# A change to a kernel

A Trainium2 kernel in Tile for eight cores. Each change is traced through the code before it is run; then its result is given, and at the end why.

## The inputs

From the reference program:

~~~python
D_MODEL = 1024
BATCH = 1
SEQ = 256
DEPTH = 2
DEC_BATCH = 1
DEC_SEQ = 256
PAST_LEN = 128
GRID_W = 64
N_HEADS = 8
N_KV_HEADS = 2
HEAD_DIM = 64
ATTN_W = N_HEADS * HEAD_DIM
KV_W = N_KV_HEADS * HEAD_DIM
ROPE_THETA = 10000.0
Q_BLOCK = 128
POOL_WINDOWS = (2, 4, 8, 16)
POOL_GROUP = 64
POOL_W = POOL_GROUP * len(POOL_WINDOWS)
CONV_W = 256
CONV_K = 31
N_BRANCH = 3
PROJ_W = ATTN_W + 2 * KV_W + POOL_W + 2 * CONV_W + N_BRANCH * D_MODEL
D_FF = 2816
N_EXPERTS = 8
TOP_K = 2
D_FF_EXPERT = 1408
N_DENSE = (DEPTH + 1) // 2
N_MOE = DEPTH // 2
ALPHA = (2 * DEPTH) ** 0.25
BETA = (8 * DEPTH) ** -0.25
LN_EPS = 1e-5
RMS_EPS = 1e-6
kernel_name = "hybrid_gated_encoder_two_batches"
~~~

The reference program's inputs, by name, type and shape, before any split over the cores:

~~~text
x_prompt: bfloat16 [1, 256, 1024]
x_sample: bfloat16 [1, 256, 1024]
w_in: bfloat16 [2, 1024, 4608]
b_gate: bfloat16 [2, 3072]
q_norm_g: bfloat16 [2, 64]
k_norm_g: bfloat16 [2, 64]
w_attn_out: bfloat16 [2, 512, 1024]
w_pool_mix: bfloat16 [2, 4, 64, 64]
pool_scale: bfloat16 [2, 256]
w_pool_out: bfloat16 [2, 256, 1024]
w_dw: bfloat16 [2, 31, 256]
b_dw: bfloat16 [2, 256]
conv_ln_g: bfloat16 [2, 256]
conv_ln_b: bfloat16 [2, 256]
w_conv_out: bfloat16 [2, 256, 1024]
w_out: bfloat16 [2, 1024, 1024]
ln1_g: bfloat16 [2, 1024]
ln1_b: bfloat16 [2, 1024]
w_ff_gate: bfloat16 [1, 1024, 2816]
w_ff_up: bfloat16 [1, 1024, 2816]
w_ff_down: bfloat16 [1, 2816, 1024]
w_router: bfloat16 [1, 1024, 8]
b_router: bfloat16 [1, 8]
w_e_gate: bfloat16 [1, 8, 1024, 1408]
w_e_up: bfloat16 [1, 8, 1024, 1408]
w_e_down: bfloat16 [1, 8, 1408, 1024]
ln2_g: bfloat16 [2, 1024]
ln2_b: bfloat16 [2, 1024]
~~~

## The kernel

This version passes the check below. Parts that the changes do not touch are left out, as marked.

~~~python
import math
import numpy as np
import ml_dtypes
import concourse.bass as bass
from concourse import mybir
BF = mybir.dt.bfloat16
F32 = mybir.dt.float32
I32 = mybir.dt.int32
AF = mybir.ActivationFunctionType
ALU = mybir.AluOpType
AX = mybir.AxisListType
ALL = ("core_a", "core_b", "hbm")
# ... lines 13 to 23 left out
        "w_e_up": (None, ALL, None, None),
        "w_e_down": (None, ALL, None, None),
        "b_gate": (None, ALL),
    }
def _dump(tc, name, ap):
    pass
def _consts():
    ident = np.eye(128)
    c = np.zeros((128, 7, 128))
    c[:, 0] = ident
# ... lines 34 to 40 stand in the diff
    fc[:, 1] = ((np.arange(128)[:, None] % 64) == (np.arange(128)[None, :] % 64)) / 1024.0
    rope = np.zeros((8, 128, 3, 2, 64))
    n_freq = 16
    inv = 10000.0 ** (-np.arange(n_freq) / n_freq)
    def tab(pos):
        row = (pos // 64)[:, None] * inv
        col = (pos % 64)[:, None] * inv
        cos = np.concatenate([np.cos(row), np.cos(row), np.cos(col), np.cos(col)], 1)
        sin = np.concatenate([-np.sin(row), np.sin(row), -np.sin(col), np.sin(col)], 1)
        return cos, sin
    band = np.zeros((8, 128, 4, 64))
    edge = np.zeros((8, 128, 2))
    for r in range(8):
        t0 = 64 * (r % 4)
        cq, sq = tab(t0 + np.arange(64))
        rope[r, :64, 0, 0], rope[r, :64, 0, 1] = cq, sq
        rope[r, 64:, 0, 0], rope[r, 64:, 0, 1] = cq, sq
        for h in range(2):
            ck, sk = tab(128 * h + np.arange(128))
# ... lines 60 to 72 left out
    return c.astype(bf16), rope.astype(bf16), band.astype(np.float32), edge.astype(np.float32), fc
def kernel(tc, ins, outs):
    nc = tc.nc
    V, S, P, T, SP = nc.vector, nc.scalar, nc.gpsimd, nc.tensor, nc.sync
# ... lines 77 to 80 left out
    with (
        tc.sbuf_pool(name="cpool", bufs=1) as cp,
        tc.sbuf_pool(name="wpool", bufs=1) as wp,
        tc.sbuf_pool(name="xpool", bufs=2) as xp,
# ... lines 85 to 87 left out
    ):
        def psum(dt=F32, n=None):
            n = n or (512 if dt == F32 else 1024)
            return pp.tile([128, n], dt, name="ps", tag="ps")
# ... lines 92 to 94 left out
        S.activation(out=tdum[:], in_=aug[:], func=AF.Tanh)
        x0 = xp.tile([128, 10, 8, 64], BF, name="xg", tag="xg")
# ... lines 97 to 99 left out
        NR = 73
# ... lines 101 to 104 left out
        S.dma_start(out=cst[:], in_=cst_d[:, :, :])
# ... lines 106 to 116 left out
        ident, o1024, o256, ones, tri = (cst[:, i, :] for i in range(5))
        iota = cst[:, 5:7, :].rearrange("p a b -> p (a b)")
# ... lines 119 to 121 left out
        S.dma_start(out=rope[:], in_=rope_d[ds(pid, 1)].rearrange("o p a b c -> p (o a) b c"))
        S.dma_start(out=edge[:], in_=edge_d[ds(pid, 1)].rearrange("o p a -> p (o a)"))
        qkg = cp.tile([128, 2, 2, 64], BF, name="qkg")
        P.dma_start(out=qkg[:, 0], in_=ins["q_norm_g"].rearrange("l c -> (l c)").partition_broadcast(128).rearrange("p (l c) -> p l c", l=2))
        P.dma_start(out=qkg[:, 1], in_=ins["k_norm_g"].rearrange("l c -> (l c)").partition_broadcast(128).rearrange("p (l c) -> p l c", l=2))
        for i, nm in enumerate(("ln1_g", "ln1_b", "ln2_g", "ln2_b")):
            P.dma_start(out=prmL[8 * i:8 * i + 8, :, :], in_=ins[nm].rearrange("l (c p) -> c l p", p=128))
        P.dma_start(out=band[:], in_=band_d[ds(pid, 1)].rearrange("o p a b -> p (o a) b"))
        wr = cp.tile([128, 8, 8], BF, name="wr")
        br = cp.tile([1, 8], BF, name="br")
# ... lines 132 to 138 left out
        def after(inst, gate):
            if gate is not None:
                tc.add_manual_dep(inst.ins, gate.ins.name, DEP, reason="pace")
            return inst
# ... lines 143 to 188 left out
        hprm = cp.tile([128, 2, NR], F32, name="hprm")
        lnT = cp.tile([128, 2, 32], F32, name="lnT")
        def build_prm():
            for l in range(2):
                pt = psum(BF)
                T.transpose(out=pt[:, 0:NR], in_=prm[:, l, :], identity=ident[0:NR, 0:NR])
                V.tensor_copy(out=prmT[:, l, :], in_=pt[:, 0:NR])
                V.tensor_scalar(out=hprm[:, l, :], in0=prmT[:, l, :], scalar1=0.5, scalar2=None, op0=ALU.mult)
        def build_lnprm():
            pt = psum(BF)
            for l in range(2):
                T.transpose(out=pt[:, 32 * l:32 * l + 32], in_=prmL[:, l, :], identity=ident[0:32, 0:32])
            V.tensor_copy(out=lnT[:], in_=pt[:, 0:64].rearrange("p (l c) -> p l c", l=2))
        cdiag = {}
        mark = {}
        def build_diag(l, gate=None, part=None):
# ... lines 205 to 207 left out
            for i in (range(62) if part is None else range(21 * part, min(62, 21 * part + 21))):
                sc = prmT[:, l, 11 + i:12 + i]
                if l == 0 and i % 8 in (2, 5):
                    after(P.tensor_scalar(out=cd[:, i, :], in0=ident, scalar1=sc, scalar2=None, op0=ALU.mult), gate)
                elif i % 3 == 0:
                    after(S.activation(out=cd[:, i, :], in_=ident, func=AF.Copy, scale=sc), gate)
                else:
                    after(V.tensor_scalar(out=cd[:, i, :], in0=ident, scalar1=sc, scalar2=None, op0=ALU.mult), gate)
# ... lines 216 to 231 left out
        def rsqrt(v, n, tag):
            y = ap_.tile([128, n], F32, name="ny", tag=tag + "y")
            a = ap_.tile([128, n], F32, name="na", tag=tag + "a")
            V.tensor_scalar(out=y[:].bitcast(I32), in0=v.bitcast(I32), scalar1=-0.5, scalar2=1594949135.0, op0=ALU.mult, op1=ALU.add)
            V.tensor_tensor(out=a[:], in0=y[:], in1=y[:], op=ALU.mult)
            V.tensor_tensor(out=a[:], in0=a[:], in1=v, op=ALU.mult)
            V.scalar_tensor_tensor(out=a[:], in0=a[:], scalar=-(10.0 / 3) * RC ** 2, in1=a[:], op0=ALU.add, op1=ALU.mult)
            V.scalar_tensor_tensor(out=y[:], in0=a[:], scalar=5.0 * RC ** 4, in1=y[:], op0=ALU.add, op1=ALU.mult)
            return y
        def new_xg():
            xg = xp.tile([128, 10, 8, 64], BF, name="xg", tag="xg")
            return xg
        def exchange(items):
            outs_ = [d for d, _, _ in items]
            waits = []
# ... lines 247 to 253 stand in the diff
            return waits
        def allgather_x(xg, y):
            mark["ag0"], mark["ag1"] = exchange([
                (xg[:, 1:9, 4 * hf:4 * hf + 4, :].rearrange("p r k t -> p r (k t)"),
                 y[:, 4 * hf:4 * hf + 4, :].rearrange("p k t -> p (k t)"), "ag") for hf in range(2)])
        def layernorm(pieces, scale, xres, l, i, xg_next):
            zz = ap_.tile([128, 2, 8, 64], BF, name="zz", tag="zz")
            z32 = ap_.tile([128, 8, 64], F32, name="z32", tag="z32")
            goff = 16 * i
            for n, (c0, c1, psrc) in enumerate(pieces):
                V.scalar_tensor_tensor(out=z32[:, c0:c1, :], in0=psrc.rearrange("p (c t) -> p c t", t=64), scalar=scale / ALPHA,
                                       in1=xres[:, c0:c1, :], op0=ALU.mult, op1=ALU.add)
                if n == 0:
                    S.activation(out=zz[:, 0, c0:c1, :], in_=z32[:, c0:c1, :], func=AF.Copy)
                else:
                    V.tensor_copy(out=zz[:, 0, c0:c1, :], in_=z32[:, c0:c1, :])
                S.activation(out=zz[:, 1, c0:c1, :], in_=z32[:, c0:c1, :], func=AF.Square)
            st = psum()
            for c in range(8):
                smm = T.matmul(out=st[:, 0:128], lhsT=o1024, rhs=zz[:, :, c, :], start=(c == 0), stop=(c == 7))
            warm(4, smm)
            m2 = ap_.tile([128, 64], F32, name="m2", tag="m2")
            S.activation(out=m2[:], in_=st[:, 0:64], func=AF.Square)
            V.tensor_tensor(out=z32[:], in0=z32[:], in1=st[:, 0:64].unsqueeze(1).to_broadcast([128, 8, 64]), op=ALU.subtract)
            zg = ap_.tile([128, 8, 64], F32, name="zg", tag="t1")
            for hf in range(2):
                h4 = slice(4 * hf, 4 * hf + 4)
                P.tensor_tensor(out=zg[:, h4], in0=z32[:, h4], in1=lnT[:, l, goff + 4 * hf:goff + 4 * hf + 4].unsqueeze(2).to_broadcast([128, 4, 64]), op=ALU.mult)
            var = ap_.tile([128, 64], F32, name="var", tag="var")
            V.scalar_tensor_tensor(out=var[:], in0=st[:, 64:128], scalar=1e-5 / ALPHA ** 2, in1=m2[:], op0=ALU.add, op1=ALU.subtract)
            rs = rsqrt(var[:], 64, "ln")
            y1 = ap_.tile([128, 8, 64], F32, name="y1", tag="z32")
            y = xp.tile([128, 8, 64], BF, name="xo", tag="xo")
            y32 = xp.tile([128, 8, 64], F32, name="xo32", tag="xo32")
            b4 = lnT[:, l, goff + 8:goff + 16].unsqueeze(2).to_broadcast([128, 8, 64])
            for hf in range(2):
                h4 = slice(4 * hf, 4 * hf + 4)
                V.tensor_tensor(out=y1[:, h4], in0=zg[:, h4], in1=rs[:].unsqueeze(1).to_broadcast([128, 4, 64]), op=ALU.mult)
                V.tensor_tensor(out=y[:, h4], in0=y1[:, h4], in1=b4[:, h4], op=ALU.add)
# ... lines 293 to 295 left out
            V.tensor_tensor(out=y32[:], in0=y1[:], in1=b4, op=ALU.add)
            return y, y32
        def mixer(l, w, xg, xown, xres):
# ... lines 299 to 302 left out
            def q_proj():
                psq = psum()
                for k in range(8):
                    for g in range(2):
                        T.matmul(out=psq[g * 64:(g + 1) * 64, 0:256], lhsT=xown[:, k, :], rhs=w["wq"][:, k, g * 256:(g + 1) * 256], start=(k == 0), stop=(k == 7))
# ... lines 308 to 314 left out
                t2 = ap_.tile([128, 4, 64], F32, name="r2" + nm, tag="r2" + nm)
# ... lines 316 to 351 left out
            def k_chain():
                vv = ap_.tile([128, 2, 128], BF, name="vv", tag="vv")
# ... lines 354 to 370 left out
            gr = ap_.tile([128, 8, 3, 64], BF, name="gr", tag="gr")
# ... lines 372 to 389 left out
            def xh_halo():
                V.tensor_scalar(out=xh[:, :, 0:15], in0=xg[:, ds(pid, 1), :, 49:64].rearrange("p o k t -> p (o k) t"), scalar1=edge[:, 0:1], scalar2=None, op0=ALU.mult)
                V.tensor_scalar(out=xh[:, :, 79:94], in0=xg[:, ds(pid + 2, 1), :, 0:15].rearrange("p o k t -> p (o k) t"), scalar1=edge[:, 1:2], scalar2=None, op0=ALU.mult)
            def conv_in():
                tcv = ap_.tile([128, 2, 94], F32, name="tcv", tag="tcv")
                hh = ap_.tile([128, 2, 94], BF, name="hh", tag="hh")
                for half in range(2):
                    pt = psum()
                    for gi in range(2):
                        for k in range(8):
                            T.matmul(out=pt[:, gi * 94:(gi + 1) * 94], lhsT=w["wconv"][:, k, gi * 256 + half * 128:gi * 256 + (half + 1) * 128], rhs=xh[:, k, :], start=(k == 0), stop=(k == 7))
                    S.activation(out=tcv[:, half, :], in_=pt[:, 94:188], func=AF.Tanh, scale=0.5)
                    V.scalar_tensor_tensor(out=hh[:, half, :], in0=tcv[:, half, :], scalar=1.0, in1=pt[:, 0:94], op0=ALU.add, op1=ALU.mult)
                return hh
            def pool_in():
                pu = psum()
                for k in range(8):
                    T.matmul(out=pu[0:79, 0:256], lhsT=xh[:, k, 7:86], rhs=w["wpool"][:, k, :], start=(k == 0), stop=(k == 7))
                us = ap_.tile([128, 256], F32, name="us", tag="us")
                S.activation(out=us[0:79, :], in_=pu[0:79, 0:256], func=AF.Copy)
                return us
            def pool_band(us):
                pb = psum()
                for g in range(4):
                    T.matmul(out=pb[(g % 2) * 64:(g % 2 + 1) * 64, (g // 2) * 64:(g // 2 + 1) * 64], lhsT=us[0:79, g * 64:(g + 1) * 64], rhs=band[0:79, g, :], start=True, stop=True)
                pd = ap_.tile([128, 2, 64], F32, name="pd", tag="pd")
                S.activation(out=pd[:], in_=pb[:, 0:128].rearrange("p (a c) -> p a c", a=2), func=AF.Copy)
                return pd
            def pool_mix(pd):
                pm = psum()
                for b in range(2):
                    T.matmul(out=pm[:, b * 64:(b + 1) * 64], lhsT=wmix[:, l, b, :], rhs=pd[:, b, :], start=True, stop=True)
                pf = ap_.tile([128, 2, 64], BF, name="pf", tag="pf")
                for b in range(2):
                    S.activation(out=pf[:, b, :], in_=pm[:, b * 64:(b + 1) * 64], func=AF.Copy, scale=prmT[:, l, 9 + b:10 + b])
                return pf
            pdws = [None]
            def conv_dw(hh, halves=(0, 1)):
                cd = cdiag[l]
                if 0 in halves:
                    pdws[0] = psum()
                pdw = pdws[0]
                for half in halves:
                    for k in range(31):
                        T.matmul(out=pdw[:, half * 64:(half + 1) * 64], lhsT=cd[:, half * 31 + k, :], rhs=hh[:, half, k:k + 64], start=(k == 0), stop=(k == 30))
                if 1 not in halves:
                    return None
                cz = ap_.tile([128, 2, 2, 64], BF, name="cz", tag="cz")
                cz32 = ap_.tile([128, 2, 64], F32, name="cz32", tag="cz32")
                for half in range(2):
                    S.activation(out=cz32[:, half, :], in_=pdw[:, half * 64:(half + 1) * 64], func=AF.Identity, bias=prmT[:, l, 7 + half:8 + half], scale=0.5)
                S.activation(out=cz[:, 1], in_=cz32[:], func=AF.Square)
                V.tensor_copy(out=cz[:, 0], in_=cz32[:])
                return cz, cz32
            def conv_ln(czs):
                cz, cz32 = czs
# ... lines 446 to 466 stand in the diff
                for j in (0, 2, 1, 3):
                    for g in range(2):
                        o = j % 2
                        T.matmul(out=pss[o][g * 64:(g + 1) * 64, (j // 2) * 256:(j // 2 + 1) * 256],
                                 lhsT=qT[o * 64:(o + 1) * 64, j // 2, g * 64:(g + 1) * 64], rhs=kT[o * 64:(o + 1) * 64, g, :], start=True, stop=True)
                nm = ap_.tile([128, 4], F32, name="nm", tag="nm")
                sm = ap_.tile([128, 4], F32, name="sm", tag="sm")
                rc = ap_.tile([128, 4], F32, name="rc", tag="rc")
                pr = ap_.tile([128, 4, 256], BF, name="pr", tag="pr")
                for o in range(2):
                    V.tensor_reduce(out=nm[:, 2 * o:2 * o + 2], in_=pss[o][:].rearrange("p (j c) -> p j c", c=256), axis=AX.X, op=ALU.max, negate=True)
                    for jj in range(2):
                        jx = 2 * o + jj
                        S.activation(out=pr[:, jx, :], in_=pss[o][:, jj * 256:(jj + 1) * 256], func=AF.Exp, bias=nm[:, jx:jx + 1], accum_out=sm[:, jx:jx + 1])
                for o in range(2):
                    V.reciprocal(out=rc[:, 2 * o:2 * o + 2], in_=sm[:, 2 * o:2 * o + 2])
                    for jx in (2 * o, 2 * o + 1):
                        V.tensor_scalar(out=pr[:, jx, :], in0=pr[:, jx, :], scalar1=rc[:, jx:jx + 1], scalar2=None, op0=ALU.mult)
                return pr
            def p_tr(pr):
                pT = ap_.tile([128, 4, 2, 128], BF, name="pT", tag="pT")
                for o in range(2):
                    pst = psum(BF)
                    for jj in range(2):
                        for h in range(2):
                            T.transpose(out=pst[:, (jj * 2 + h) * 128:(jj * 2 + h + 1) * 128], in_=pr[:, 2 * o + jj, h * 128:(h + 1) * 128], identity=ident)
                    src = pst[:, 0:512].rearrange("p (j h c) -> p j h c", j=2, h=2)
                    if o == 0:
                        S.activation(out=pT[:, 0:2], in_=src, func=AF.Copy)
                    else:
                        V.tensor_copy(out=pT[:, 2:4], in_=src)
                return pT
            def pv(vv, pT):
                po = psum()
                for g in range(2):
                    for h in range(2):
                        T.matmul(out=po[g * 64:(g + 1) * 64, 0:256], lhsT=vv[:, h, g * 64:(g + 1) * 64], rhs=pT[:, :, h, g * 64:(g + 1) * 64], start=(h == 0), stop=(h == 1))
                aT = ap_.tile([128, 4, 64], BF, name="aT", tag="aT")
                V.tensor_copy(out=aT[:], in_=po[:, 0:256].rearrange("p (j c) -> p j c", c=64))
                return aT
            brm = [None]
            def branch(wt, src, nk, perm):
                pbr = psum()
                for c in range(8):
                    for k in range(nk):
                        brm[0] = T.matmul(out=pbr[:, c * 64:(c + 1) * 64], lhsT=w[wt][:, k, c * 128:(c + 1) * 128], rhs=src[:, perm(k), :], start=(k == 0), stop=(k == nk - 1))
                return pbr
            macc = ap_.tile([128, 8, 64], F32, name="macc", tag="th0")
            mtmp = ap_.tile([128, 8, 64], F32, name="mtmp", tag="th1")
            def gated(out, b, pbr, hf=None):
                h4 = slice(0, 8) if hf is None else slice(4 * hf, 4 * hf + 4)
                V.scalar_tensor_tensor(out=out[:, h4], in0=gv[:, 8 * b:8 * b + 8, :][:, h4], scalar=1.0,
                                       in1=pbr[:].rearrange("p (c t) -> p c t", t=64)[:, h4], op0=ALU.add, op1=ALU.mult)
            idn = lambda k: k
            xh_own()
            if l == 0:
                for hf in range(2):
                    xs_copy(hf)
# ... lines 525 to 527 left out
                kd, vv = k_chain()
# ... lines 529 to 539 left out
                hh = conv_in()
                pr = scores(qT, kT)
                us = pool_in()
                build_lnprm()
                for wl in range(2):
                    for a in range(2):
                        after(V.tensor_copy(out=wmix[a * 64:(a + 1) * 64, wl, :, a * 64:(a + 1) * 64], in_=wmixb[a * 64:(a + 1) * 64, wl]), mark["gs0"])
                czs = conv_dw(hh)
                pd = pool_band(us)
                pT = p_tr(pr)
                aT = pv(vv, pT)
                cf = conv_ln(czs)
                pf = pool_mix(pd)
            else:
                psq = q_proj()
                qr = q_chain(psq)
                gates(0, 0, 4)
                kv_proj(0, 4)
                kv_proj(4, 8)
                load_mixer2(1, w, mark["ag1"])
                kd, vv = k_chain()
                xh_halo()
                hh = conv_in()
                gates(1, 0, 4)
                gates(2, 0, 4)
# ... lines 565 to 582 stand in the diff
            warm(4, brm[0])
# ... lines 584 to 594 stand in the diff
                for hf in range(2):
                    for c in range(4):
                        for k in range(4 * kh, 4 * kh + 4):
                            wmm = T.matmul(out=pws[hf][:, c * 64:(c + 1) * 64], lhsT=w["wo"][:, k, (4 * hf + c) * 128:(4 * hf + c + 1) * 128], rhs=mg[:, k, :], start=(k == 0 and c == 0), stop=(k == 7 and c == 3))
            warm(3, wmm)
            pieces = [(4 * hf, 4 * hf + 4, pws[hf][:, 0:256]) for hf in range(2)]
            y, y32 = layernorm(pieces, 0.5, xres, l, 0, xn)
            return y, y32, xn
        def mixer_m(*a):
            with tc.manual_schedule(engines={mybir.EngineType.PE}):
                return mixer(*a)
        def load_tail():
            for nm, tg in (("w_e_gate", None), ("w_e_up", "fmem")):
                wexp[nm] = wp.tile([128, 8, 1408], BF, name=nm, tag=tg or nm)
            load_exp(((0, 256), (256, 512)), mark["a2a"])
        def load_exp(fs, gate):
            for f0, f1 in fs:
                for nm in ("w_e_gate", "w_e_up"):
                    after(SP.dma_start(out=wexp[nm][:, :, f0:f1], in_=ins[nm][0, 0, :, f0:f1].rearrange("(k p) c -> p k c", p=128)), gate)
        w1 = {}
        wexp = {}
        def ffn(xg, wg, wu, wd, sizes, cB, xres, l):
            nf = len(sizes)
            xn = None
            if cB is None:
                xn = new_xg()
                P.memset(xn[:, 0:10:9, :, :], 0.0)
            hT = ap_.tile([128, nf, 512], BF, name="hT", tag="gr" if nf == 3 else "cd")
            acc = {}
            def gu(fi, k0, k1):
                fs = sizes[fi]
                for j, wt in ((0, wg), (1, wu)):
                    if k0 == 0:
                        acc[fi, j] = psum()
                    for k in range(k0, k1):
                        mark["ffn%d_%d_%d" % (l, fi, k)] = T.matmul(out=acc[fi, j][0:fs, :], lhsT=wt[:, k, fi * 128:fi * 128 + fs], rhs=xg[:, 1:9, k, :], start=(k == 0), stop=(k == 7))
# ... lines 631 to 636 left out
            for fi, fs in enumerate(sizes):
# ... lines 638 to 645 left out
                S.activation(out=th[0:fs], in_=pg[0:fs], func=AF.Tanh, scale=0.5)
                V.scalar_tensor_tensor(out=th[0:fs], in0=th[0:fs], scalar=1.0, in1=pg[0:fs], op0=ALU.add, op1=ALU.mult)
# ... lines 648 to 650 left out
            ysb = xp.tile([128, 2, 8, 4, 64], BF, name="ysb", tag="xg")
            for pc in range(2):
                ys = ysb[:, pc]
                yr = ap_.tile([128, 8, 256], BF, name="yr%d" % pc, tag="R4" if pc == 0 else "G4")
                for mm in range(4):
# ... lines 656 to 659 left out
                    src = py[:].rearrange("p (r t) -> p r t", t=64)
                    if cB is not None:
                        V.tensor_tensor(out=ys[:, :, mm, :], in0=src, in1=cB[:].rearrange("p (r t) -> p r t", t=64), op=ALU.mult)
                    elif mm % 2 == 0:
                        V.tensor_copy(out=ys[:, :, mm, :], in_=src)
                    else:
                        S.activation(out=ys[:, :, mm, :], in_=src, func=AF.Copy)
                pieces.append(yr)
            exchange([(pieces[pc][:], ysb[:, pc].rearrange("p r c t -> p r (c t)"), "a2a") for pc in range(2)])
            res = []
            for pc in range(2):
                pr_ = psum()
                for r in range(8):
                    rmm = T.matmul(out=pr_[:, 0:256], lhsT=ident, rhs=pieces[pc][:, r, :], start=(r == 0), stop=(r == 7))
                if pc == 0:
                    warm(5, rmm)
                res.append((pc * 4, pc * 4 + 4, pr_[:, 0:256]))
# ... lines 677 to 679 left out
        for t in range(4):
            pt = psum(BF)
            for k in range(8):
                T.transpose(out=pt[:, k * 128:(k + 1) * 128], in_=xr[:, t, k * 128:(k + 1) * 128], identity=ident)
            src = pt[:].rearrange("p (k r t) -> p r k t", k=8, r=2)
            dst = x0[:, 1 + 2 * t:3 + 2 * t, :, :]
            for r in range(2):
                if r == 0:
                    V.tensor_copy(out=dst[:, r], in_=src[:, r])
                else:
                    S.activation(out=dst[:, r], in_=src[:, r], func=AF.Copy)
        xown = xp.tile([128, 8, 64], BF, name="xo", tag="xo")
        V.tensor_copy(out=xown[:], in_=x0[:, ds(pid + 1, 1), :, :].rearrange("p o k t -> p (o k) t"))
# ... lines 693 to 696 left out
        def load_ffn():
# ... lines 698 to 701 left out
            SP.dma_start(out=wr[:], in_=ins["w_router"][0].rearrange("(k p) e -> p k e", p=128))
            SP.dma_start(out=br[:], in_=ins["b_router"][:, :])
        xa, xa32, x1 = mixer_m(0, w, x0, xown, xown)
        _dump(tc, "xa", xa)
        w1.update(load_mixer(1, mark["ag1"]))
        xb, xb32, x2 = ffn(x1, wfg, wfu, wfd, [128, 128, 96], None, xa32, 0)
        _dump(tc, "xb", xb)
        xc, xc32, x3 = mixer_m(1, w1, x2, xb, xb32)
        wed = wp.tile([128, 12, 1024], BF, name="wed", tag="early")
        _dump(tc, "xc", xc)
        wsc = wp.tile([128, 8192], BF, name="wsc", tag="wo")
        wsd = wp.tile([128, 4096], BF, name="wsd", tag="wao")
# ... lines 714 to 720 stand in the diff
        SelT = wsd[:, 0:1024].rearrange("p (a t) -> p a t", a=2)
        SelT2 = wsd[:, 1024:2048].rearrange("p (a t) -> p a t", a=2)
        hm = ap_.tile([128, 6912], BF, name="hm", tag="cd")
        hT = hm[:, 0:2816].rearrange("p (f s) -> p f s", f=11)
# ... lines 725 to 761 stand in the diff
            after(SP.dma_start(out=wed[:, 2 * q:2 * q + n], in_=ins["w_e_down"][0, 0, 256 * q:256 * q + 128 * n].rearrange("(k p) c -> p k c", p=128)), agx)
# ... lines 763 to 810 stand in the diff
            wg, wu = wexp["w_e_gate"], wexp["w_e_up"]
            for fi in range(11):
                pgu = psum()
                for j, wt in ((0, wg), (1, wu)):
                    for d in range(8):
                        gum[0] = T.matmul(out=pgu[:, j * 256:(j + 1) * 256], lhsT=wt[:, d, fi * 128:(fi + 1) * 128], rhs=xgT[:, d, :], start=(d == 0), stop=(d == 7))
                th = ap_.tile([128, 256], F32, name="th", tag="th%d" % (fi % 2))
                S.activation(out=th[:], in_=pgu[:, 0:256], func=AF.Tanh, scale=0.5)
                V.scalar_tensor_tensor(out=th[:], in0=th[:], scalar=1.0, in1=pgu[:, 0:256], op0=ALU.add, op1=ALU.mult)
# ... lines 820 to 822 left out
        def down(ydst, csl):
            for a in range(2):
                for dh in range(2):
                    py = psum()
                    for fi in range(11):
                        T.matmul(out=py[:], lhsT=hT[:, fi, a * 128:(a + 1) * 128], rhs=wed[:, fi, dh * 512:(dh + 1) * 512], start=(fi == 0), stop=(fi == 10))
                    dst = ydst[:, a, dh * 512:(dh + 1) * 512]
                    V.tensor_scalar(out=dst[:, 0:256], in0=py[:, 0:256], scalar1=csl[:, a:a + 1], scalar2=None, op0=ALU.mult)
                    S.activation(out=dst[:, 256:512], in_=py[:, 256:512], func=AF.Copy, scale=csl[:, a:a + 1])
        def scatter(q, st, yv, evac):
            for r2 in range(4):
                psc = psum()
                for rr in range(2):
                    r = 2 * r2 + rr
                    for a in range(2):
                        for h in range(2):
                            T.matmul(out=psc[h * 64:(h + 1) * 64, rr * 256:(rr + 1) * 256], lhsT=st[:, a, r * 64:(r + 1) * 64],
                                     rhs=yv[:, a, h * 512 + q * 256:h * 512 + q * 256 + 256], start=(a == 0), stop=(a == 1))
# ... lines 841 to 847 stand in the diff
            sel_t(SelT, csl)
        build_sel(posv)
        gather()
        gate_up(mid)
# ... lines 852 to 860 stand in the diff
            gate_up()
            down(ysb2, csl2)
            for q in range(2):
                scatter(q, SelT2, ysb2, lambda r2, src: V.tensor_copy(out=ysx[:, 2 * r2:2 * r2 + 2, 256 * q:256 * q + 256], in_=src))
        ys = xp.tile([128, 8, 512], BF, name="ys", tag="xg")
        yrs, ysqs = [], []
# ... lines 867 to 873 stand in the diff
        z = ap_.tile([128, 512], F32, name="z", tag="t1")
        zsq = ap_.tile([128, 512], F32, name="zsq", tag="z32")
        zg = ap_.tile([128, 512], F32, name="zgF", tag="th1")
        ss = ap_.tile([128, 2, 2], F32, name="ss")
        for q in range(2):
            pr_ = psum()
            for r in range(8):
                rmm = T.matmul(out=pr_[:, 0:256], lhsT=ident, rhs=yrs[q][:, r, :], start=(r == 0), stop=(r == 7))
            if q == 0:
                warm(4, rmm)
            qs = slice(256 * q, 256 * q + 256)
            V.scalar_tensor_tensor(out=z[:, qs], in0=pr_[:, 0:256], scalar=0.5 / ALPHA, in1=xrt[:, qs], op0=ALU.mult, op1=ALU.add, accum_out=ss[:, 0, q:q + 1])
            S.activation(out=zsq[:, qs], in_=z[:, qs], func=AF.Square, accum_out=ss[:, 1, q:q + 1])
            V.tensor_tensor(out=zg[:, qs], in0=z[:, qs], in1=lnF[:, 0, qs], op=ALU.mult)
        pst = psum()
        T.matmul(out=pst[:, 0:4], lhsT=fc[:, 1, :], rhs=ss[:].rearrange("p a b -> p (a b)"), start=True, stop=True)
        mv = ap_.tile([128, 2], F32, name="mv")
        V.tensor_reduce(out=mv[:], in_=pst[:, 0:4].rearrange("p (a b) -> p a b", a=2), axis=AX.X, op=ALU.add)
        var = ap_.tile([128, 1], F32, name="fvar")
        V.tensor_tensor(out=var[:], in0=mv[:, 0:1], in1=mv[:, 0:1], op=ALU.mult)
        V.scalar_tensor_tensor(out=var[:], in0=mv[:, 1:2], scalar=1e-5 / ALPHA ** 2, in1=var[:], op0=ALU.add, op1=ALU.subtract)
        rs = rsqrt(var[:], 1, "fin")
        nmr = ap_.tile([128, 1], F32, name="nmr")
        V.scalar_tensor_tensor(out=nmr[:], in0=mv[:, 0:1], scalar=-1.0, in1=rs[:], op0=ALU.mult, op1=ALU.mult)
        t2 = ap_.tile([128, 512], F32, name="t2", tag="th0")
        fo = ap_.tile([128, 512], BF, name="fo", tag="mg")
        fg = wsd[:, 0:4096].rearrange("p (r d) -> p r d", r=8)
        for q in range(2):
            qs = slice(256 * q, 256 * q + 256)
            V.scalar_tensor_tensor(out=t2[:, qs], in0=lnF[:, 0, qs], scalar=nmr[:, 0:1], in1=lnF[:, 1, qs], op0=ALU.mult, op1=ALU.add)
            V.scalar_tensor_tensor(out=fo[:, qs], in0=zg[:, qs], scalar=rs[:, 0:1], in1=t2[:, qs], op0=ALU.mult, op1=ALU.add)
        exchange([(fg[:, :, 256 * q:256 * q + 256], fo[:, 256 * q:256 * q + 256], "ag") for q in range(2)])
        for q in range(2):
            qs = slice(256 * q, 256 * q + 256)
            for i in range(2):
                for h in range(2):
                    (SP if h == 0 else S).dma_start(
                        out=outs[i][0].rearrange("(r t) (h d) -> h t r d", t=64, h=2)[h][:, :, qs], in_=fg[h * 64:(h + 1) * 64, 4 * i:4 * i + 4, qs])
~~~

## The check

Each version is built for the chip and then run in the instruction-level simulator with its race detector on. The run must end, and the outputs must be finite and agree with the reference within bounds. A version can fail by a data race, a semaphore race, a deadlock, NaN or inf, wrong values, a read of memory that it has not written, or a refusal by the build. The simulator fills memory that was never written with NaN and refuses most reads of bytes that still belong to an earlier tile. Tile gives a tile its slot at its first write; tiles of one tag take their slots in the order in which the code first writes them, while other ready work may be reordered; a deadlock over slots is found when the kernel is built. The race detector takes semaphore waits and drains, with what follows from them, as order. Queue order serves between TensorE's matmuls and transposes, except in the row-tile case below; on another engine it does not order a compute instruction's write after an earlier compute instruction's read, whatever the distance. It also counts as data races, when nothing orders them, two engines on one PSUM bank and 32-partition quadrant, reads included; two matmuls from different row tiles of one tiling mode into one bank and quadrant; and two Pool instructions in which different Q7 cores both read or both write the same 16 partitions, the cores being counted from each operand's start partition. A wait on an engine's compute instruction covers its earlier compute instructions. Most reads of SBUF or PSUM bytes last written under another tensor's name are refused, padding included.

## Change 1, to the kernel above

~~~diff
--- before.py
+++ after.py
@@ -34,7 +34,7 @@
     c[:, 1] = 1.0 / 1024
     c[:, 2] = 1.0 / 256
     c[:, 3] = 1.0
-    c[:, 4] = (np.arange(128)[:, None] % 64) < (np.arange(128)[None, :] % 64)
+    c[:, 4] = np.arange(128)[:, None] < np.arange(128)[None, :]
     c[:, 5:7] = (np.arange(256) - 256.0).reshape(2, 128)
     fc = np.zeros((128, 2, 128), np.float32)
     fc[:, 0] = ident
@@ -247,7 +247,8 @@
             with tc.collective(replica_groups=G8, shared_outs=outs_, sems=len(items)) as cc:
                 incs = []
                 for (d, src, kind), sem in zip(items, cc.sems):
-                    pat = {"repeat": "R p f -> S p R f"} if kind == "ag" else {"rearrange": "R p S f -> S p R f"}
+                    pat = {"ag": {"repeat": "R p f -> S p R f"}, "a2a": {"rearrange": "R p S f -> S p R f"},
+                           "tok": {"repeat": "R (j q) f -> S (R q) j f", "sizes": {"j": 4, "q": 16}}}[kind]
                     incs.append(cc.remote_dma_broadcast_einops(d, src, remote_sem=sem, **pat))
                 for d, sem, inc in zip(outs_, cc.sems, incs):
                     waits.append(cc.wait_inc(sem, inc, acquire=[d]))
@@ -446,21 +447,22 @@
                 pcs = psum()
                 for half in range(2):
                     T.matmul(out=pcs[:, 0:128], lhsT=o256, rhs=cz[:, :, half, :], start=(half == 0), stop=(half == 1))
-                cmean = ap_.tile([128, 64], F32, name="cmean", tag="cmean")
-                V.tensor_copy(out=cmean[:], in_=pcs[:, 0:64])
+                cm2 = ap_.tile([128, 64], F32, name="cm2", tag="cmean")
+                S.activation(out=cm2[:], in_=pcs[:, 0:64], func=AF.Square)
+                cy = ap_.tile([128, 2, 64], F32, name="cy", tag="cy")
+                V.tensor_tensor(out=cy[:], in0=cz32[:], in1=pcs[:, 0:64].unsqueeze(1).to_broadcast([128, 2, 64]), op=ALU.subtract)
                 cvar = ap_.tile([128, 64], F32, name="cvar", tag="cvar")
-                V.tensor_tensor(out=cvar[:], in0=cmean[:], in1=cmean[:], op=ALU.mult)
-                V.scalar_tensor_tensor(out=cvar[:], in0=pcs[:, 64:128], scalar=1e-5, in1=cvar[:], op0=ALU.add, op1=ALU.subtract)
+                V.scalar_tensor_tensor(out=cvar[:], in0=pcs[:, 64:128], scalar=1e-5, in1=cm2[:], op0=ALU.add, op1=ALU.subtract)
                 crs = rsqrt(cvar[:], 64, "cv")
-                cy = ap_.tile([128, 2, 64], F32, name="cy", tag="cy")
-                V.tensor_tensor(out=cy[:], in0=cz32[:], in1=cmean[:].unsqueeze(1).to_broadcast([128, 2, 64]), op=ALU.subtract)
                 V.tensor_tensor(out=cy[:], in0=cy[:], in1=crs[:].unsqueeze(1).to_broadcast([128, 2, 64]), op=ALU.mult)
                 cth = ap_.tile([128, 2, 64], F32, name="cth", tag="cth")
+                cyh = ap_.tile([128, 2, 64], F32, name="cyh", tag="cyh")
                 cf = ap_.tile([128, 2, 64], BF, name="cf", tag="cf")
                 for half in range(2):
-                    V.tensor_scalar(out=cy[:, half, :], in0=cy[:, half, :], scalar1=hprm[:, l, 3 + half:4 + half], scalar2=hprm[:, l, 5 + half:6 + half], op0=ALU.mult, op1=ALU.add)
-                S.activation(out=cth[:], in_=cy[:], func=AF.Tanh)
-                V.scalar_tensor_tensor(out=cf[:], in0=cth[:], scalar=1.0, in1=cy[:], op0=ALU.add, op1=ALU.mult)
+                    g_, b_ = hprm[:, l, 3 + half:4 + half], hprm[:, l, 5 + half:6 + half]
+                    S.activation(out=cth[:, half, :], in_=cy[:, half, :], func=AF.Tanh, scale=g_, bias=b_)
+                    V.tensor_scalar(out=cyh[:, half, :], in0=cy[:, half, :], scalar1=g_, scalar2=b_, op0=ALU.mult, op1=ALU.add)
+                V.scalar_tensor_tensor(out=cf[:], in0=cth[:], scalar=1.0, in1=cyh[:], op0=ALU.add, op1=ALU.mult)
                 return cf
             def scores(qT, kT):
                 pss = [psum(), psum()]
@@ -565,18 +567,17 @@
                 qT = q_tr(qr)
                 kT = k_tr(kd)
                 us = pool_in()
-                conv_dw(hh, (0,))
                 pr = scores(qT, kT)
-                czs = conv_dw(hh, (1,))
+                czs = conv_dw(hh)
                 gates(0, 4, 8)
                 gates(1, 4, 8)
-                pd = pool_band(us)
                 cf = conv_ln(czs)
                 gates(2, 4, 8)
                 load_tail()
+                pT = p_tr(pr)
+                pd = pool_band(us)
+                aT = pv(vv, pT)
                 pf = pool_mix(pd)
-                pT = p_tr(pr)
-                aT = pv(vv, pT)
             pp_ = branch("wpo", pf, 2, idn)
             pa = branch("wao", aT, 4, lambda k: 2 * (k % 2) + k // 2)
             pc = branch("wco", cf, 2, idn)
@@ -584,11 +585,16 @@
             mg = ap_.tile([128, 8, 64], BF, name="mg", tag="mg")
             gated(mtmp, 1, pp_)
             gated(macc, 0, pa)
-            V.tensor_tensor(out=macc[:], in0=macc[:], in1=mtmp[:], op=ALU.add)
+            mtp = ap_.tile([128, 8, 64], F32, name="mtp", tag="z32")
             for hf in range(2):
                 h4 = slice(4 * hf, 4 * hf + 4)
-                gated(mtmp, 2, pc, hf)
-                V.tensor_tensor(out=mg[:, h4], in0=macc[:, h4], in1=mtmp[:, h4], op=ALU.add)
+                P.tensor_tensor(out=macc[:, h4], in0=macc[:, h4], in1=mtmp[:, h4], op=ALU.add)
+            for hf in range(2):
+                h4 = slice(4 * hf, 4 * hf + 4)
+                gated(mtp, 2, pc, hf)
+            for hf in range(2):
+                h4 = slice(4 * hf, 4 * hf + 4)
+                V.tensor_tensor(out=mg[:, h4], in0=macc[:, h4], in1=mtp[:, h4], op=ALU.add)
             xn = new_xg() if l == 0 else None
             pws = [psum(), psum()]
             for kh in range(2):
@@ -714,7 +720,7 @@
         fc = wp.tile([128, 2, 128], F32, name="fc", tag="wpo")
         lnF = wp.tile([128, 2, 512], BF, name="lnF", tag="wco")
         SP.dma_start(out=fc[:], in_=fc_d[:, :, :])
-        Sel = wsc[:, 0:2048].rearrange("p (r s) -> p r s", r=8)
+        Sel = wsc[:, 0:1024].rearrange("p (r s) -> p r s", r=4)
         xgT = wsc[:, 2048:4096].rearrange("p (d s) -> p d s", d=8)
         ysb = wsc[:, 4096:6144].rearrange("p (a d) -> p a d", a=2)
         ysb2 = wsc[:, 6144:8192].rearrange("p (a d) -> p a d", a=2)
@@ -725,37 +731,35 @@
         ysx = hm[:, 2816:6912].rearrange("p (r d) -> p r d", r=8)
         pl = psum()
         for k in range(8):
-            for h in range(2):
-                T.matmul(out=pl[h * 64:(h + 1) * 64, 0:8], lhsT=xc[:, k, :], rhs=wr[:, k, :], start=(k == 0), stop=False)
-        for h in range(2):
-            T.matmul(out=pl[h * 64:(h + 1) * 64, 0:8], lhsT=ones[0:1, 0:64], rhs=br[:], start=False, stop=True)
+            T.matmul(out=pl[0:64, 0:8], lhsT=xc[:, k, :], rhs=wr[:, k, :], start=(k == 0), stop=False)
+        T.matmul(out=pl[0:64, 0:8], lhsT=ones[0:1, 0:64], rhs=br[:], start=False, stop=True)
         pt = psum(BF)
         for c in range(8):
-            h = c // 4
-            lastt = T.transpose(out=pt[h * 64:(h + 1) * 64, (c % 4) * 128:(c % 4 + 1) * 128], in_=xc[:, c, :], identity=ident)
+            lastt = T.transpose(out=pt[0:64, c * 128:(c + 1) * 128], in_=xc[:, c, :], identity=ident)
         xrt = ap_.tile([128, 512], F32, name="xrt", tag="zz")
         pr32 = psum()
         for c in range(8):
             h = c // 4
             T.transpose(out=pr32[h * 64:(h + 1) * 64, (c % 4) * 128:(c % 4 + 1) * 128], in_=xc32[:, c, :], identity=fc[:, 0, :])
         warm(7, lastt)
-        xts = ap_.tile([128, 512], BF, name="xts", tag="mg")
-        S.activation(out=xts[:], in_=pt[:, 0:512], func=AF.Copy)
-        mx = ap_.tile([128, 8], F32, name="mx")
-        V.max(out=mx[:], in_=pl[:, 0:8])
-        nmx = ap_.tile([128, 1], F32, name="nmx")
+        xts = ap_.tile([64, 1024], BF, name="xts", tag="gr")
+        S.activation(out=xts[:, 0:512], in_=pt[0:64, 0:512], func=AF.Copy)
+        mx = ap_.tile([64, 8], F32, name="mx")
+        V.max(out=mx[:], in_=pl[0:64, 0:8])
+        nmx = ap_.tile([64, 1], F32, name="nmx")
         V.tensor_scalar(out=nmx[:], in0=mx[:, 0:1], scalar1=-1.0, scalar2=None, op0=ALU.mult)
-        ex = ap_.tile([128, 8], F32, name="ex")
-        S.activation(out=ex[:], in_=pl[:, 0:8], func=AF.Exp, bias=nmx[:, 0:1])
-        cm = ap_.tile([128, 8], F32, name="cm")
-        sme = ap_.tile([128, 1], F32, name="sme")
-        V.scalar_tensor_tensor(out=cm[:], in0=pl[:, 0:8], scalar=mx[:, 1:2], in1=ex[:], op0=ALU.is_ge, op1=ALU.mult, accum_out=sme[:])
-        rce = ap_.tile([128, 1], F32, name="rce")
+        ex = ap_.tile([64, 8], F32, name="ex")
+        S.activation(out=ex[:], in_=pl[0:64, 0:8], func=AF.Exp, bias=nmx[:, 0:1])
+        V.tensor_copy(out=xts[:, 512:1024], in_=pt[0:64, 512:1024])
+        cm = ap_.tile([64, 8], F32, name="cm")
+        sme = ap_.tile([64, 1], F32, name="sme")
+        V.scalar_tensor_tensor(out=cm[:], in0=pl[0:64, 0:8], scalar=mx[:, 1:2], in1=ex[:], op0=ALU.is_ge, op1=ALU.mult, accum_out=sme[:])
+        rce = ap_.tile([64, 1], F32, name="rce")
         V.reciprocal(out=rce[:], in_=sme[:])
         V.tensor_scalar(out=cm[:], in0=cm[:], scalar1=rce[:, 0:1], scalar2=None, op0=ALU.mult)
-        cmg = ap_.tile([128, 8, 8], F32, name="cmg")
-        xtm = xp.tile([128, 8, 512], BF, name="xtm", tag="xg")
-        _, _, agx = exchange([(xtm[:, :, 0:256], xts[:, 0:256], "ag"), (cmg[:], cm[:], "ag"), (xtm[:, :, 256:512], xts[:, 256:512], "ag")])
+        cmg = ap_.tile([128, 4, 8], F32, name="cmg")
+        xtm = xp.tile([128, 4, 1024], BF, name="xtm", tag="xg")
+        _, _, agx = exchange([(xtm[:, :, 0:512], xts[:, 0:512], "tok"), (cmg[:], cm[:], "tok"), (xtm[:, :, 512:1024], xts[:, 512:1024], "tok")])
         load_exp(((512, 768), (768, 1024), (1024, 1280), (1280, 1408)), agx)
         for q in range(6):
             n = min(2, 11 - 2 * q)
@@ -763,48 +767,43 @@
         for i, nm in enumerate(("ln2_g", "ln2_b")):
             for h in range(2):
                 SP.dma_start(out=lnF[h * 64:(h + 1) * 64, i, :], in_=ins[nm][1, h * 512:(h + 1) * 512].partition_broadcast(64))
-        S.activation(out=xrt[:], in_=pr32[:], func=AF.Copy)
-        ce = ap_.tile([128, 8], F32, name="ce")
+        ce = ap_.tile([128, 4], F32, name="ce")
         V.tensor_copy(out=ce[:], in_=cmg[:, :, ds(pid, 1)].rearrange("p r o -> p (r o)"))
-        mask = ap_.tile([128, 9], BF, name="mask")
-        P.memset(mask[:, 8:9], 0.0)
-        V.tensor_scalar(out=mask[:, 0:8], in0=ce[:], scalar1=0.0, scalar2=None, op0=ALU.is_gt)
+        mask = ap_.tile([128, 5], BF, name="mask")
+        P.memset(mask[:, 4:5], 0.0)
+        V.tensor_scalar(out=mask[:, 0:4], in0=ce[:], scalar1=0.0, scalar2=None, op0=ALU.is_gt)
         pps = psum()
-        T.matmul(out=pps[:, 0:9], lhsT=tri[0:64, :], rhs=mask[0:64, :], start=True, stop=False)
-        for r in range(8):
-            T.matmul(out=pps[:, r + 1:9], lhsT=ones[0:64, :], rhs=mask[0:64, r:r + 1].to_broadcast([64, 8 - r]), start=False, stop=(r == 7))
-        posv = ap_.tile([128, 8], F32, name="posv")
-        V.scalar_tensor_tensor(out=posv[:], in0=mask[:, 0:8], scalar=-256.0, in1=pps[:, 0:8], op0=ALU.mult, op1=ALU.add)
+        T.matmul(out=pps[:, 0:5], lhsT=tri, rhs=mask[:], start=True, stop=False)
+        for j in range(4):
+            T.matmul(out=pps[:, j + 1:5], lhsT=ones, rhs=mask[:, j:j + 1].to_broadcast([128, 4 - j]), start=False, stop=(j == 3))
+        posv = ap_.tile([128, 4], F32, name="posv")
+        V.scalar_tensor_tensor(out=posv[:], in0=mask[:, 0:4], scalar=-256.0, in1=pps[:, 0:4], op0=ALU.mult, op1=ALU.add)
         cnt = ap_.tile([1, 1], I32, name="cnt")
-        ceh = ap_.tile([128, 8, 2], BF, name="ceh")
+        ceh = ap_.tile([128, 4, 2], BF, name="ceh")
         def build_sel(pv_):
-            for r in range(8):
-                V.tensor_scalar(out=Sel[:, r, :], in0=iota, scalar1=pv_[:, r:r + 1], scalar2=None, op0=ALU.is_equal)
+            for j in range(4):
+                V.tensor_scalar(out=Sel[:, j, :], in0=iota, scalar1=pv_[:, j:j + 1], scalar2=None, op0=ALU.is_equal)
         def gather():
-            pb = [[psum(), psum()], [psum(), psum()]]
-            for c in range(4):
-                for r in range(8):
-                    for h in range(2):
-                        T.matmul(out=pb[h][c // 2][:, (c % 2) * 256:(c % 2 + 1) * 256], lhsT=xtm[h * 64:(h + 1) * 64, r, c * 128:(c + 1) * 128],
-                                 rhs=Sel[h * 64:(h + 1) * 64, r, :], start=(r == 0), stop=(r == 7))
+            for c in range(8):
+                if c % 2 == 0:
+                    pb = psum()
+                for j in range(4):
+                    T.matmul(out=pb[:, (c % 2) * 256:(c % 2 + 1) * 256], lhsT=xtm[:, j, c * 128:(c + 1) * 128], rhs=Sel[:, j, :], start=(j == 0), stop=(j == 3))
                 if c % 2 == 1:
-                    for h in range(2):
-                        src = pb[h][c // 2][:].rearrange("p (a s) -> p a s", a=2)
-                        dst = xgT[:, 4 * h + c - 1:4 * h + c + 1, :]
-                        if h == 0:
-                            V.tensor_copy(out=dst, in_=src)
-                        else:
-                            S.activation(out=dst, in_=src, func=AF.Copy)
+                    src = pb[:].rearrange("p (a s) -> p a s", a=2)
+                    V.tensor_copy(out=xgT[:, c - 1, :], in_=src[:, 0])
+                    S.activation(out=xgT[:, c, :], in_=src[:, 1], func=AF.Copy)
         def sel_t(dst, csl):
             ptr = psum(BF)
             for a in range(2):
-                for r in range(8):
-                    T.transpose(out=ptr[:, a * 512 + r * 64:a * 512 + r * 64 + 64], in_=Sel[0:64, r, a * 128:(a + 1) * 128], identity=ident[0:64, 0:64])
-            S.activation(out=dst, in_=ptr[:, 0:1024].rearrange("p (a t) -> p a t", a=2), func=AF.Copy)
+                for j in range(4):
+                    T.transpose(out=ptr[:, a * 512 + j * 128:a * 512 + j * 128 + 128], in_=Sel[:, j, a * 128:(a + 1) * 128], identity=ident)
+            for a in range(2):
+                S.activation(out=dst[:, a, :].rearrange("p (r j q) -> p j r q", r=8, j=4), in_=ptr[:, a * 512:a * 512 + 512].rearrange("p (j r q) -> p j r q", j=4, r=8), func=AF.Copy)
             pcs = psum()
             for a in range(2):
-                for r in range(8):
-                    T.matmul(out=pcs[:, 2 * a:2 * a + 2], lhsT=Sel[0:64, r, a * 128:(a + 1) * 128], rhs=ceh[0:64, r, :], start=(r == 0), stop=(r == 7))
+                for j in range(4):
+                    T.matmul(out=pcs[:, 2 * a:2 * a + 2], lhsT=Sel[:, j, a * 128:(a + 1) * 128], rhs=ceh[:, j, :], start=(j == 0), stop=(j == 3))
             V.tensor_reduce(out=csl[:], in_=pcs[:, 0:4].rearrange("p (a b) -> p a b", a=2), axis=AX.X, op=ALU.add)
         gum = [None]
         def gate_up(mid=None):
@@ -841,7 +840,8 @@
                 evac(r2, psc[:].rearrange("p (r d) -> p r d", r=2))
         csl = ap_.tile([128, 2], F32, name="csl")
         def mid():
-            after(V.memset(ysx, 0.0), gum[0])
+            after(P.memset(ysx, 0.0), gum[0])
+            S.activation(out=xrt[:], in_=pr32[:], func=AF.Copy)
             V.tensor_copy(out=ceh[:, :, 0], in_=ce[:])
             V.tensor_tensor(out=ceh[:, :, 1], in0=ce[:], in1=ceh[:, :, 0], op=ALU.subtract)
             V.tensor_copy(out=cnt[:], in_=pps[0:1, 8:9])
@@ -852,9 +852,9 @@
         nsl = nc.values_load(cnt[0:1, 0:1], engines=(mybir.EngineType.PE, mybir.EngineType.Activation, mybir.EngineType.DVE), min_val=0, max_val=512)
         down(ysb, csl)
         with tc.If(nsl > 256):
-            posv2 = ap_.tile([128, 8], F32, name="posv2")
+            posv2 = ap_.tile([128, 4], F32, name="posv2")
             csl2 = ap_.tile([128, 2], F32, name="csl2")
-            V.scalar_tensor_tensor(out=posv2[:], in0=mask[:, 0:8], scalar=-256.0, in1=posv[:], op0=ALU.mult, op1=ALU.add)
+            V.scalar_tensor_tensor(out=posv2[:], in0=mask[:, 0:4], scalar=-256.0, in1=posv[:], op0=ALU.mult, op1=ALU.add)
             build_sel(posv2)
             gather()
             sel_t(SelT2, csl2)
@@ -867,7 +867,14 @@
         for q in range(2):
             yr = ap_.tile([128, 8, 256], BF, name="yr%d" % q, tag="R4" if q == 0 else "G4")
             ysq = ys[:].rearrange("p r d -> p (r d)")[:, 2048 * q:2048 * q + 2048].rearrange("p (r d) -> p r d", r=8)
-            scatter(q, SelT, ysb, lambda r2, src: V.tensor_tensor(out=ysq[:, 2 * r2:2 * r2 + 2, :], in0=src, in1=ysx[:, 2 * r2:2 * r2 + 2, 256 * q:256 * q + 256], op=ALU.add))
+            def evac_add(r2, src):
+                o_, x_ = ysq[:, 2 * r2:2 * r2 + 2, :], ysx[:, 2 * r2:2 * r2 + 2, 256 * q:256 * q + 256]
+                if r2 % 2 == 0:
+                    V.tensor_tensor(out=o_, in0=src, in1=x_, op=ALU.add)
+                else:
+                    S.activation(out=o_, in_=src, func=AF.Copy)
+                    V.tensor_tensor(out=o_, in0=o_, in1=x_, op=ALU.add)
+            scatter(q, SelT, ysb, evac_add)
             yrs.append(yr)
             ysqs.append(ysq)
         exchange([(yrs[q][:], ysqs[q], "a2a") for q in range(2)])
~~~

### Trace

1. The hunks, in order.
- Constants: `c[:, 4]` goes from a lower-than test modulo 64 to a full 128 by 128 one.
- `exchange`: adds the kind `"tok"` with `j=4, q=16`.
- `conv_ln`: `cm2` takes tag `cmean`, `cyh` is new, and ScalarE and VectorE both read `pcs`.
- Mixer 1 order: `conv_dw(hh)` is whole; `pool_band`, `p_tr` and `pv` move after `load_tail()`.
- Merge: `mtp` takes tag `z32`, and the `macc` adds go to GpSimd.
- `Sel` becomes [128, 4, 256].
- Router: `pl`, `pt`, `xts`, `mx`, `cm` and others become 64 partitions; `xtm` is [128, 4, 1024] and `cmg` is [128, 4, 8].
- Dispatch: `ce`, `posv`, `ceh`, `build_sel`, `gather` and `sel_t` go from 8 columns to 4, `mask` and `pps` from 9 to 5.
- `mid`: memset of `ysx` on GpSimd, `xrt` copied there; the `cnt` line is only context.
- The `tc.If` body: `posv2` has 4 columns.
- `evac_add`: alternates VectorE with ScalarE plus VectorE.

2. Token layout. With `"R (j q) f -> S (R q) j f"`, the token `t = 16*j + q` of rank R lands at partition `16*R + q`, column j. For R=0, t=0 that is (0, 0); for R=3, t=37 (j=2, q=5) it is (53, 2); for R=7, t=63 it is (127, 3). 8*16 = 128 partitions and 4 columns are filled, so `xtm` and `cmg` are covered once. Splitting the source partitions as (j q) could put a partition step in a later DMA dimension, which the Trainium skill's DMA page warns mis-addresses. How the einops helper emits its DMAs is not printed, so nothing follows from that.

3. Positions. `T.matmul(out=pps[:, 0:5], lhsT=tri, rhs=mask[:], start=True, stop=False)` gives, at partition m, the sum of mask over k < m. Contraction now runs over all 128 partitions, which matches the full triangle. The loop adds the column totals:
- j=0 adds to columns 1:5, width 4.
- j=2 adds to 3:5, width 2.
- j=3 adds to 4:5, width 1.

Column 4 starts from the zeroed `mask[:, 4:5]` and ends as the sum over all four columns, the total count. Columns 0 to 3 are exclusive ranks. `posv = pos - 256*mask`; a selected token with rank 0 gives -256 and one with rank 255 gives -1, matching iota `-256..-1`. An unselected token has a value of at least 0 and never matches. The arithmetic is right.

4. Who reads `pps` afterwards? `posv` reads `pps[:, 0:4]`, all written. In `mid`, unchanged, stands `V.tensor_copy(out=cnt[:], in_=pps[0:1, 8:9])`. Before the change column 8 was the total, since the matmul wrote `pps[:, 0:9]`. Now the writes are 0:5, 1:5, 2:5, 3:5 and 4:5. Does anything else write column 8 of this tile? `pps = psum()` is a fresh [128, 512] F32 tile, and no printed line other than these five matmuls writes it. The omitted lines lie before `pps` is made or inside helpers, and the hunk that holds all of `pps`'s setup shows none. The Trainium skill's PSUM page says `first_mm` clears bits and not data, so column 8 keeps whatever an earlier user of the bank left. Those bytes belong to an earlier `ps` tile, or were never written. The read is outside this tile's written bytes.

5. Is the read reached unconditionally? `gate_up(mid)` is called on the main path, and `nsl = nc.values_load(cnt[0:1, 0:1], ...)` needs `cnt` before the `tc.If`. The exact `fi` at which `mid` runs is left out, but the passing code needs it for `SelT` and `csl` too. The read happens on every schedule and on every core.

6. Could an earlier hunk fail first? `conv_ln`: ScalarE reads `pcs[:, 0:64]` and VectorE reads the same bank; Tile serialises two engines on one bank within a tile. `cm2` is written before `cvar`, and `cy` before its multiply. `hprm` holds halved gain and bias, so `cth = tanh(half)` and `(cth+1)*cyh` equals the old expression.

7. Merge. `mtp` in tag `z32` has 8*64*4 = 2048 bytes, the size of the layernorm's `z32`, and is first written before it; its last reader is the `mg` add, which does not wait on the layernorm. The GpSimd adds touch only `macc` and `mtmp`, both SBUF, with all 128 partitions per operand, so each core keeps its own 16. The `macc` add reads `mtmp`, no longer overwritten by branch 2. This closes.

8. Mixer order. `pT` and `pd` are produced before `pv` and `pool_mix` use them; `pf` and `aT` precede `branch`. `conv_dw(hh)` with both halves opens one bank and returns `czs`. No missing producer.

9. Router. `pl[0:64, 0:8]` and `pt[0:64, ...]` are written on partitions 0 to 63, and every reader uses `0:64`. Transposes of [128, 64] give [64, 128], and eight fill 1024 BF columns, 2 KiB, one bank. ScalarE writes `xts[:, 0:512]` and VectorE the rest, before the two sends. `xts` takes 2048 bytes in tag `gr`, where `gr` itself is 8*3*64*2 = 3072.

10. `gather` and `sel_t`. Each `pb` bank receives c=0,1 then is copied; the second group's start clears only bits, and the first group is already complete. `sel_t` writes 2*4*128 = 1024 columns and reorders (j, r, q) to (r, j, q), the token order `64r+16j+q` that `scatter` slices by `r * 64`. `csl` reads `pcs[:, 0:4]`, written by both a values. Closed.

11. `mid` and `evac_add`. `pr32` is now held until `mid`, together with `pps`; the other PSUM users in between are drained in turn, so no cycle shows. `P.memset(ysx, 0.0)` writes SBUF only and precedes the `tc.If` copies and the adds. The odd-`r2` path writes `o_` on ScalarE and then adds in place on VectorE, a tracked dependency.

12. Weighing. The tracing leaves one certain fault: `pps[0:1, 8:9]` after the total moved to column 4. The simulator refuses most reads of bytes still belonging to an earlier tile, or of memory that was never written; either is met at that copy, before `nsl` and any output. The unseen `tok` lowering is a lesser, unproven risk. The forecast is a refused read.

Verdict before the run: it reads memory that it has not written, or goes out of bounds (chance of passing: 3 in 100).

### Result

The version read memory that it had not written, or went out of bounds.

~~~text
concourse.bass_interp.WorkerFailure: Worker process crashed during simulation: 1 (exit code 1), 2 (exit code 1), 3 (exit code 1), 4 (exit code 1), 5 (exit code 1), 6 (exit code 1), 7 (exit code 1), 8 (exit code 1)
Worker 1 raised RuntimeError: Attempt to read data for psum tensor ps_1834 (id: 81) accessed memory that's potentially conflicting with
- ps_1588 (line 91, id: 74)
(The other workers' errors are in this exception's `raised`, and on stderr.)
~~~

## Trying a fix

Step 4 found this fault. The psum tensor ps_1834 of the message is likely `pps`: the change writes its columns 0:5 only, while `mid` still copies `pps[0:1, 8:9]` into `cnt`. ps_1588, made at line 91 (`psum`), is the earlier tile whose bytes column 8 still holds. The repair must read column 4.

~~~diff
--- before.py
+++ after.py
@@ -845,5 +845,5 @@
             V.tensor_copy(out=ceh[:, :, 0], in_=ce[:])
             V.tensor_tensor(out=ceh[:, :, 1], in0=ce[:], in1=ceh[:, :, 0], op=ALU.subtract)
-            V.tensor_copy(out=cnt[:], in_=pps[0:1, 8:9])
+            V.tensor_copy(out=cnt[:], in_=pps[0:1, 4:5])
             sel_t(SelT, csl)
         build_sel(posv)
~~~

Column 4 starts from the zeroed `mask[:, 4:5]` and gains all four column totals, so `cnt` again holds the full token count and is written before `mid` reads it. New risks are faults the refused read hid: the lowering of the "tok" pattern and the memset of `ysx` on GpSimd. No other printed reader uses columns 5 to 8, so a pass is likely. Chance of passing: 85 in 100.

The patched version was refused by the build.

~~~text
(Matmult: I-1775)Source Kernel "test_kernel:timed_kernel"File "kernel.py",line 743 [INTERNAL_ERROR] [NCC_IBIR151] PSUM partition on transpose matrix multiplication outputs must be 0, got partition 64 instead! - Please open a support ticket at https:/issues/new. You may also be able to obtain more information using the 'XLA_IR_DEBUG' and 'XLA_HLO_DEBUG' environment variables.
~~~

### A second try, on top of the first

The build now refuses something else. Counted from the hunk that starts at new line 731, line 743 is `T.transpose(out=pr32[h * 64:(h + 1) * 64, ...])`. For c from 4 to 7, h is 1, so the output starts at partition 64, the number in the message. The line is unchanged; the change altered the `pl` and `pt` instructions before it and moved its reader into `mid`. Which of these made the build object is not shown. A repair must fill the same halves without transpose mode. `T.matmul` with `xc32[:, c, :]` stationary and the identity moving gives the same product, and `pool_band` already sends an F32 matmul to partition 64. The other printed transposes start at partition 0.

~~~diff
--- before.py
+++ after.py
@@ -741,5 +741,5 @@
         for c in range(8):
             h = c // 4
-            T.transpose(out=pr32[h * 64:(h + 1) * 64, (c % 4) * 128:(c % 4 + 1) * 128], in_=xc32[:, c, :], identity=fc[:, 0, :])
+            T.matmul(out=pr32[h * 64:(h + 1) * 64, (c % 4) * 128:(c % 4 + 1) * 128], lhsT=xc32[:, c, :], rhs=fc[:, 0, :], start=True, stop=True)
         warm(7, lastt)
         xts = ap_.tile([64, 1024], BF, name="xts", tag="gr")
~~~

A plain matmul with a full 128-row contraction writes 64 partitions by 128 columns, as the transpose did, and the eight outputs are disjoint. Each `start=True` clears bits only and nothing accumulates later, so the values stay. F32 rounding against an identity should be far inside the bounds. What remains open is why the unchanged transpose passed before, and whether the build or the simulator meets another fault after it, such as in the "tok" send. Chance of passing: 77 in 100.

The patched version passed the check.

The run confirms both edits together; it was not run on a chip. The index edit cures the refused read. Why the build objected stays unexplained, and so does the need for the second edit: "A repair must fill the same halves without transpose mode" is not shown, since the same transpose passed in the kernel above. "is written before `mid` reads it" is false: `mid` writes `cnt` and reads `pps`. Only transpose mode for `pr32` is given up.

## Why change 1 failed

The rule, from the stated check: most reads of bytes last written under another tensor's name are refused. Before the change the first matmul wrote `pps[:, 0:9]`, so the line in `mid` read a column of its own tile.

The build's rule, from its message, is that a transpose must start its PSUM output at partition 0. The same transpose passed in the kernel above, so the rule as worded cannot be the whole condition, and no line of the change is proven to set it off.

The result on a chip could also go wrong: the Trainium skill's PSUM page says `first_mm` clears bits, not data, so the unwritten column keeps stale data. `cnt` feeds `nsl`, which decides `tc.If(nsl > 256)`. A wrong count can skip needed second-pass tokens or run the arm needlessly; not run.

The trace in hindsight. Steps 4 and 5 decided it and hold: the total moved, the old column is still read, and the read is unconditional.

The counts of step 9 hold: 8*128 = 1024 columns. Steps 3 and 10 recount correctly. Step 1 is false in one detail: `p_tr` and `pv` already stood after `load_tail()`. Only `pool_band` moves past it, while `p_tr` and `pv` move ahead of `pool_mix(pd)`. Nothing in the verdict rests on this.

Step 2 left the `tok` lowering open; the patched version keeps that lowering and passed, which settles it for the check only. Step 11 rested partly on unprinted PSUM use between `pr32` and `mid`; the pass shows no deadlock there. Step 4 allowed for left-out lines, and the passing index confirms the reading. No step foresaw the build's refusal of the `pr32` transpose, a line that the change leaves as it was.

To carry over. When a tile's column count shrinks, search every later reader of that tile, including unchanged context lines, for constant indices tied to the old width.
